# A change to a kernel

A Trainium2 kernel in raw Bass. Each change is traced through the code before it is run; then its result is given, and at the end why.

## The inputs

From the reference program:

~~~python
D_MODEL = 1024
BATCH = 1
SEQ = 256
DEPTH = 2
N_MIXERS = 4
ALPHA = (2 * DEPTH) ** 0.25
BETA = (8 * DEPTH) ** -0.25
LN_EPS = 1e-5
ML_HEADS = 4
ML_DV = D_MODEL // ML_HEADS
ML_DK = ML_DV // 2
ML_CHUNK = 64
ML_IN = 2 * ML_HEADS * ML_DK + 2 * D_MODEL + 4 * ML_HEADS
GLA_HEADS = 4
GLA_DK = D_MODEL // 2 // GLA_HEADS
GLA_DV = D_MODEL // GLA_HEADS
GLA_RANK = 16
GLA_TAU = 16.0
GLA_CHUNK = 32
GLA_IN = 2 * GLA_HEADS * GLA_DK + 2 * D_MODEL + 2 * GLA_RANK
LRU_WIDTH = D_MODEL
LRU_BLOCKS = 4
LRU_BW = LRU_WIDTH // LRU_BLOCKS
CONV_WIDTH = 4
LRU_C = 8.0
LRU_IN = 2 * LRU_WIDTH
MLA_HEADS = 8
MLA_NOPE = 128
MLA_ROPE = 64
MLA_DV = 128
MLA_Q_RANK = 384
MLA_KV_RANK = 256
MLA_IN = MLA_Q_RANK + MLA_KV_RANK + MLA_ROPE
ROPE_THETA = 10000.0
Q_BLOCK = 128
N_EXPERTS = 16
EXPERT_FF = 1024
CAPACITY_FACTOR = 2
N_MLSTM = (DEPTH - 0 + N_MIXERS - 1) // N_MIXERS
N_GLA = (DEPTH - 1 + N_MIXERS - 1) // N_MIXERS
N_LRU = (DEPTH - 2 + N_MIXERS - 1) // N_MIXERS
DEPTH_2 = 1
def setup_inputs(seed=0):
    out = dict(first_inputs(seed))
    for name, value in second_inputs(seed + 1).items():
        if name != "x":
            out[name + "_2"] = value
    return out
def setup_inputs(seed=0):
    import zlib
    import numpy as np
    out = dict(_drawn_inputs(seed))
    spreads = {}
    factors = {'mlstm_norm_g': 8.0,
     'gla_gate_b': 5.401,
     'gla_norm_g': 8.0,
     'attn_norm_2': 7.44,
     'ffn_norm_2': 3.907,
     'conv_b_2': 3.917,
     'final_norm_2': 2.865}
    for name, (base, spread) in spreads.items():
        noise = np.random.default_rng([zlib.crc32(name.encode()), seed]).standard_normal(out[name].shape)
        drawn = base * np.exp(spread * noise) if base else spread * noise
        out[name] = __import__('jax').numpy.asarray(drawn.astype(out[name].dtype))
    for name, factor in factors.items():
        out[name] = (out[name] * factor).astype(out[name].dtype)
    return out
~~~

## The kernel

This version passes the check below. Parts that the changes do not touch are left out, as marked.

~~~python
import math
from contextlib import ExitStack
import numpy as np
import concourse.bass as bass
from concourse import mybir
ALU = mybir.AluOpType
ACT = mybir.ActivationFunctionType
AX = mybir.AxisListType
F32 = mybir.dt.float32
U8 = mybir.dt.uint8
P = 128
S = 256
TT = S // P
D = 1024
KC = D // P
DEPTH = 2
ALPHA = (2 * DEPTH) ** 0.25
LN_EPS = 1e-5
RMS_EPS = 1e-6
BIG = 1e30
H = 4
DK = 128
DV = 256
VW = DV + 1
GLA_TAU = 16.0
RANK = 16
E = 16
CAP = 2 * S // E
EG = P // CAP
NG = E // EG
AH = 16
AD = 64
BUCKETS = 32
MAXDIST = 128
FF = 2816
FB = FF // P
UPT = FF // S
SLOTS = 9
TILE = 4096
TPE = 6
T_MLSTM = 0
T_MOE = [8, 112]
T_GLA = 104
T_QKV = 208
T_WO = 214
T_UP = 216
T_DOWN = T_UP + UPT
N_DOWN = (FB + 3) // 4
LEVELS = [64, 32, 16, 8, 4, 2, 1]
WROW = 3 * P
ROOM = 9392
ROOM_SLOTS = 2
ROOM_FREE = [T_MLSTM + 5, T_GLA + 5]
T_ONCE = [base + SLOTS + ROOM_SLOTS for base in T_MOE]
ONCE = SLOTS + ROOM_SLOTS
def ring_plan():
    slots, before = [], []
    last = {s: None for s in range(SLOTS)}
    for n in range(T_DOWN + N_DOWN):
        layer = next((i for i, base in enumerate(T_MOE) if base <= n < base + E * TPE), None)
        def freed(s):
            if s < SLOTS:
                return -1 if last[s] is None else last[s]
            had = last.get((layer, s))
            return ROOM_FREE[layer] + 0.5 if had is None else had
# ... lines 66 to 73 left out
        last[key] = n
    return slots, before
SLOT_OF, TILE_BEFORE = ring_plan()
def constants():
# ... lines 78 to 80 left out
    after = np.where(i[:, None] > i[None, :], BIG, 0).astype(np.float32)
    before = np.where(i[:, None] < i[None, :], BIG, 0).astype(np.float32)
    slots = np.tile(np.arange(1, CAP + 1, dtype=np.float32), (P, 1))
# ... lines 84 to 90 left out
    half = BUCKETS // 2
# ... lines 92 to 97 left out
def build(nc, t, out):
    with ExitStack() as ctx:
        build_in(nc, t, out, ctx)
def build_in(nc, t, out, ctx):
    def sem(name):
        return ctx.enter_context(nc.semaphore(name))
    def sbuf(name, cols, dt=F32):
        return ctx.enter_context(nc.sbuf_tensor(name, [P, cols], dt))
# ... lines 106 to 129 left out
    def rooms(*sizes):
        at, got = 0, []
        for n in sizes:
            got.append(room[:, at:at + n])
            at += n
        assert at <= ROOM, at
        return got
# ... lines 137 to 170 left out
    A = gb_t[:, :].rearrange("p (s h t) -> p s h t", s=TT, h=H)
# ... lines 172 to 175 left out
    ROUNDS, FIRST_ROUND = (4, 6), 8
# ... lines 177 to 211 left out
    CONV_ORDER = [0] + [i + 1 - j for i in range(1, UPT, 2) for j in range(2)]
    conv = conv_t.rearrange("p (b n s) -> p b n s", b=2, s=S)
    conv_cols = convw_t.rearrange("p (j n) -> p j n", j=4)
# ... lines 215 to 217 left out
    PAIRS = FB // 2
    spare = ring[:, SLOT_OF[T_UP + UPT - 1] * TILE:(SLOT_OF[T_UP + UPT - 1] + 1) * TILE]
    assert SLOT_OF[T_UP + UPT - 1] not in SLOT_OF[T_DOWN:]
    left_sums = {1: xT_t[:, 0:PAIRS * P], 2: spare[:, 0:PAIRS * P], 3: conv_t[:, 0:PAIRS * P],
                 4: spare[:, PAIRS * P:2 * PAIRS * P]}
    def left_block(tt, odd):
        return ffh[:, odd::2, tt * P:(tt + 1) * P]
    def left_sum(x):
        return left_sums[x].rearrange("p (n s) -> p n s", s=P)
    def right_block(i, odd, half):
        rows = min(4, FB - 4 * i)
        w = ring[:, SLOT_OF[T_DOWN + i] * TILE:SLOT_OF[T_DOWN + i] * TILE + rows * D]
        return w.rearrange("p (k n) -> p k n", k=rows)[:, odd::2, 512 * half:512 * (half + 1)]
    STEPS = (1, 2, 3, 6, 5, 7, 4)
    V_MLSTM, O_MLSTM, V_GLA, QK_GLA, O_GLA, V_ATT, Q_ATT, K_ATT, O_ATT = range(9)
    UPS = range(9, 9 + UPT // 2)
    T_BLOCK = (T_MLSTM + 2, T_MLSTM + 6, T_GLA, T_GLA + 2, T_GLA + 6, T_QKV, T_QKV + 2, T_QKV + 4, T_WO,
               *range(T_UP + 1, T_DOWN, 2))
    OUTPUTS, TURNED = (O_MLSTM, O_GLA, O_ATT), (QK_GLA, Q_ATT, K_ATT, *UPS)
    HALF = KC // 2
    BLOCK_BANKS = [{1: a, 2: b, 3: c, 6: a, 5: d, 7: a, 4: b} for a, b, c, d in (
        (0, 1, 2, 3), (4, 5, 6, 7), (0, 1, 2, 3), (2, 3, 0, 1), (4, 5, 6, 7), (4, 5, 6, 7), (0, 1, 2, 3), (4, 5, 6, 7),
        (4, 5, 6, 7), *(((0, 1, 2, 3) if u % 2 == 0 else (4, 5, 6, 7)) for u in UPS))]
    SUMS_OF = (0, 1, 2, 2, 3, 4, 4, 4, 5, *(6 for _ in UPS))
    sums_room = {2: gb_t[:, :], 4: room[:, 6144:6144 + 2048]}
    def tokens_block(tt, second):
        return xT[:, HALF * second:HALF * (second + 1), tt * P:(tt + 1) * P]
    def tokens_sum(u, x):
        r = sums_room.get(SUMS_OF[u], acc_t[:, :])
        return r[:, 512 * (x - 1):512 * x].rearrange("p (k s) -> p k s", s=P)
    def weight_block(u, second, columns):
        w = slot(T_BLOCK[u] + (1 - columns if u in OUTPUTS else columns)).rearrange("p (k n) -> p k n", k=KC)
        return w[:, HALF * second:HALF * (second + 1)]
    def product_done(eng, u, x, k=HALF - 1):
        if x == 4 or (x == 5 and u in OUTPUTS):
            eng.wait_ge(tile_used, T_BLOCK[u] + (1 if x == 5 else 2))
        else:
            counts = {1: 1, 2: 2, 3: 3 + k, 6: 7, 5: 8, 7: 8 if u in OUTPUTS else 9}
            eng.wait_ge(out_done, sum(8 if v in OUTPUTS else 9 for v in range(u)) + counts[x])
    PS = [ctx.enter_context(nc.psum_tensor(f"bank{i}", [P, 512], F32)) for i in range(8)]
    bias_dram = nc.dram_tensor("bias_rows_dram", (AH, WROW), F32, kind="Internal")
# ... lines 259 to 337 left out
    taps_done, conv_done, ff_silu, ff_ready = sem("taps_done"), sem("conv_done"), sem("ff_silu"), sem("ff_ready")
# ... lines 339 to 341 left out
    left_ready, down_step, sums_taken = sem("left_ready"), sem("down_step"), sem("sums_taken")
# ... lines 343 to 345 left out
    def slot(n):
        s = SLOT_OF[n]
        if s < SLOTS:
            return ring[:, s * TILE:(s + 1) * TILE]
        at = ROOM - (SLOTS + ROOM_SLOTS - s) * TILE
        return room[:, at:at + TILE]
    def tile_rows(n):
        if n in T_ONCE:
            return once_rows
        return [slot(n)[:, k * D:(k + 1) * D] for k in range(4)]
    def landings(n):
        twice = range(T_UP, T_DOWN)
        return 16 * sum(2 if m in twice else 1 for m in range(n + 1) if SLOT_OF[m] == SLOT_OF[n])
    def arrived(pe, n):
        pe.wait_ge(landed[SLOT_OF[n]], landings(n))
    class Chain:
        def __init__(self, eng, s):
            self.eng, self.s, self.n = eng, s, 0
        def link(self, ins):
            self.n += 1
            ins.then_inc(self.s, 1)
            self.eng.wait_ge(self.s, self.n)
    N_LEVELS = len(LEVELS) + 1
    def moved(ap, offset, *dims):
        return bass.AP(ap.tensor, ap.offset + offset, [ap.ap[0], *dims])
    def reversed_tiles(ap, n):
        return moved(ap, P - 1, [P, n], [-1, P])
    U_X0, U_Y0, U_M0, U_X1, U_Y1, U_M1, U_ATT, U_FFN, U_OUT = range(9)
    def tokens_count(use, tt):
        if use == U_ATT:
            return TT * (use - 1) + 2 * (tt + 1)
        return TT * (use - 1 + (use >= U_ATT)) + tt + 1
    def pieces_before(layer):
        return 4 * layer
    HEAD_NORMS, LAYER_NORMS, RMS_NORMS = (0, 3), (1, 2, 4, 5), (6, 7, 8)
    def root_count(n, tt):
        if n in (LAYER_NORMS[3], RMS_NORMS[0]):
            return TT * LAYER_NORMS[3] + 2 * tt + (1 if n == LAYER_NORMS[3] else 2)
        return TT * n + tt + 1
    def var_count(n, tt):
        return TT * n + tt + 1
    block = ctx.enter_context(nc.Block())
    @block.sync
    def _(sp):
        def free(n):
            if TILE_BEFORE[n] is not None:
                sp.wait_ge(tile_used, TILE_BEFORE[n] + 1)
                if TILE_BEFORE[n] in [T_BLOCK[u] for u in OUTPUTS]:
                    sp.wait_ge(weights_summed[4], HALF * (T_BLOCK.index(TILE_BEFORE[n]) + 1))
            elif SLOT_OF[n] >= SLOTS:
                sp.wait_ge(tokens_ready, tokens_count(U_Y0 if n < T_GLA else U_Y1, TT - 1))
        def load(n, src, dst=None):
            free(n)
            sp.dma_start(slot(n) if dst is None else dst, src).then_inc(landed[SLOT_OF[n]], 16)
        def columns(n, w, first, count):
            v = w.rearrange("(k p) n -> p k n", p=P)
            for j in range(count):
                load(n + j, v[:, :, first + 512 * j:first + 512 * (j + 1)],
                     slot(n + j).rearrange("p (k n) -> p k n", k=KC))
        def out_columns(n, w):
            v = w.rearrange("(k p) n -> p k n", p=P)
            for j in (1, 0):
                load(n + 1 - j, v[:, :, 512 * j:512 * (j + 1)], slot(n + 1 - j).rearrange("p (k n) -> p k n", k=KC))
        def experts(layer):
            ws = [t[w][layer].rearrange("e (p r k) n -> e r p (k n)", p=P, k=4)
                  for w in ("moe_w_gate", "moe_w_up", "moe_w_down")]
            for i in range(E * TPE):
                e, c = divmod(i, TPE)
                n, src = T_MOE[layer] + i, ws[c // 2][e, c % 2]
                if n in T_ONCE:
                    sp.wait_ge(logits_part, layer + 1)
                    sp.dma_start(gb_t[:, :], src[:, 0:2 * D]).then_inc(once_landed, 16)
                    for k in (2, 3):
                        sp.dma_start(once_rows[k], src[:, k * D:(k + 1) * D]).then_inc(once_landed, 16)
                elif i < E * TPE - 1:
                    load(n, src)
                else:
                    dst, src = (x.rearrange("p (k n) -> p k n", k=4) for x in (slot(n), src))
                    free(n)
                    sp.dma_start(dst[:, :, 0:512], src[:, :, 0:512]).then_inc(last_columns_landed, 16)
                    sp.dma_start(dst[:, :, 512:D], src[:, :, 512:D]).then_inc(landed[SLOT_OF[n]], 16)
        for tt in range(TT):
            sp.dma_start(x_tok[:, tt], t["x"][0, tt * P:(tt + 1) * P]).then_inc(x_landed[tt], 16)
# ... lines 429 to 477 left out
    def _(pool):
        def row(dst, src, s):
            pool.dma_start(dst, src.partition_broadcast(P)).then_inc(s, 16)
        def norm_rows(g, b):
            row(gain_row, g, rows_landed)
            row(bias_row, b, rows_landed)
# ... lines 484 to 499 left out
        def output_gate(layer, part):
            pool.wait_ge(piece_out, pieces_before(layer) + 2 + part)
            pool.wait_ge(gain_landed, 16 * (layer + 1))
            c = slice(512 * min(part, 1), 512 * min(part, 1) + 512)
            for i in (range(TT) if part == 0 else (part - 1,)):
                last = nc.gpsimd.tensor_tensor(gate[:, i, c], gate[:, i, c], ng_t[:, c], ALU.mult)
            last.then_inc(gate_ready, 1)
        def first_weight_sums(u):
            for j in range(2):
                arrived(pool, T_BLOCK[u] + j)
            for k in range(HALF):
                a, b = weight_block(u, 0, 1)[:, k], weight_block(u, 0, 0)[:, k]
                nc.gpsimd.tensor_tensor(a, a, b, ALU.subtract).then_inc(weights_summed[1], 1)
        def last_weight_sums(u):
            for x, second in ((3, 0), (4, 1)):
                for k in range(HALF):
                    product_done(pool, u, x - 2)
                    pool.wait_ge(weights_summed[2], HALF * u + k + 1)
                    a, b = weight_block(u, 1, 1)[:, k], weight_block(u, second, 0)[:, k]
                    nc.gpsimd.tensor_tensor(b, a, b, ALU.subtract).then_inc(weights_summed[x], 1)
        def moe_small(layer, u_moe):
            for tt in range(TT):
                pool.wait_ge(tokens_ready, tokens_count(u_moe, tt))
                nc.gpsimd.tensor_copy(x_perm[:, tt], x_tok[:, tt].rearrange("p (n k) -> p k n", k=KC)
                                      ).then_inc(perm_ready, 1)
            rows = [t["ln_g"][layer, 1], t["ln_b"][layer, 1], t["attn_norm_2"][0]]
            for i in range(ROUNDS[layer] // 2):
                pool.dma_start(norm_blocks[8 * i:8 * i + 8], rows[i].rearrange("(n p) -> n p", p=P)
                               ).then_inc(blocks_landed, 16)
# ... lines 529 to 554 left out
        HS = H * S
# ... lines 556 to 592 left out
        def bias_of(g):
            if g >= 2:
                pool.wait_ge(max_done, 4 * (g - 1))
            src = bass.AP(bias_dram, 4 * g * WROW, [[1, P], [WROW, 4], [1, S]])
            pool.dma_start(bias_flip[:, g % 2], src).then_inc(bias_landed[g % 2], 16)
        for g in range(2):
            bias_of(g)
# ... lines 600 to 612 left out
    def _(pe):
        mm = nc.tensor.matmul
        turn = nc.tensor.transpose
        def keep_busy(n, bank, left=consts[:, 0:P], right=consts[:, 0:S]):
            for _ in range(n):
                mm(bank[:, 0:right.shape[-1]], left, right, start=True, stop=True, skip_group_check=True)
        def turn_only(src, use, i):
            if use == U_X0:
                pe.wait_ge(x_landed[i], 16)
                pe.wait_ge(ident_landed, 16)
            else:
                pe.wait_ge(tokens_ready, tokens_count(use, i))
            for k in range(KC):
                if k == 4 and use in (U_Y0, U_Y1):
                    pe.wait_ge(heads_act, TT * (use == U_Y1) + i + 1)
                last = turn(PS[2 * i + k // 4][:, (k % 4) * P:(k % 4 + 1) * P], src[:, i, k * P:(k + 1) * P], ident)
                if k % 4 == 3:
                    last.then_inc(tr_done, 1)
        def turned_bank(use, b):
            if b < 3:
                pe.wait_ge(tr_act, 3 * use + b + 1)
            else:
                pe.wait_ge(tr_dve, use + 1)
        def turned_tile(use, i):
            pe.wait_ge(tr_act, 3 * use + 2 + i)
            if i == 1:
                pe.wait_ge(tr_dve, use + 1)
        def transposes(src, use, between=0):
            for i in range(TT):
                turn_only(src, use, i)
                if i == 0:
                    keep_busy(between, PS[3])
        def projected(i):
            pe.wait_ge(proj_act, i + 1)
            pe.wait_ge(proj_dve, i + 1)
        def piece(layer, n, p, bank, chunks=range(KC)):
            if p % 2 == 0 and chunks[0] == 0:
                arrived(pe, n)
# ... lines 651 to 661 left out
        def block_product(u, x):
            left, second, columns = {
                1: (tokens_block(0, 0), 0, 0), 2: (tokens_block(0, 1), 1, 0), 3: (tokens_sum(u, 4), 1, 1),
                6: (tokens_sum(u, 2), 1, 1), 5: (tokens_sum(u, 1), 0, 1), 7: (tokens_sum(u, 3), 0, 0),
                4: (tokens_block(1, 1), 1, 0)}[x]
            made = {4: 4, 5: 1, 6: 2, 7: 3}
            w = weight_block(u, second, columns)
            if x in (1, 2, 3):
                arrived(pe, T_BLOCK[u] + (1 - columns if u in OUTPUTS else columns))
            if x == 3:
                pe.wait_ge(blocks_summed, 4 * SUMS_OF[u] + 3)
            elif x == 6:
                pe.wait_ge(out_taken, 9 * u + 1)
            elif x == 7:
                pe.wait_ge(blocks_summed, 4 * SUMS_OF[u] + 4)
                pe.wait_ge(out_taken, 9 * u + 4)
            for k in range(HALF):
                if x in made:
                    pe.wait_ge(weights_summed[made[x]], HALF * u + k + 1)
                bank, first = PS[BLOCK_BANKS[u][x]], x not in (6, 7) and k == 0
                if u in TURNED:
                    for c in range(4):
                        last = mm(bank[:, c * P:(c + 1) * P], w[:, k, c * P:(c + 1) * P], left[:, k],
                                  start=(first and c == 0), stop=(k == HALF - 1), skip_group_check=True)
                else:
                    last = mm(bank[:, :], left[:, k], w[:, k], start=first, stop=(k == HALF - 1),
                              skip_group_check=True)
                if x == 3 or k == HALF - 1:
                    if x == 4:
                        last.then_inc(tile_used, 1 if u in OUTPUTS else 2)
                    else:
                        last.then_inc(tile_used if x == 5 and u in OUTPUTS else out_done, 1)
        def block_project(u, use=None, src=acc):
            if use is not None:
                turn_only(src, use, 0)
# ... lines 697 to 707 left out
        def mlstm():
# ... lines 709 to 722 left out
            pe.wait_ge(small_landed[1], 32)
            mm(PS[7][0:AH, 0:S], rel_T, dist_hot, start=True, stop=True).then_inc(relb_done, 1)
            pe.wait_ge(small_landed[0], 32)
            pe.wait_ge(gates_zero, 1)
# ... lines 727 to 776 left out
            def head_sums(h):
# ... lines 778 to 790 left out
                last.then_inc(num_done, 1)
            def gate_piece(p, first, last):
                if p >= 2 and first == 0:
                    pe.wait_ge(piece_out, p - 1)
                piece(0, T_MLSTM + 4 + p // 2, p, PS[5 + 2 * (p % 2)], range(first, last))
# ... lines 796 to 810 left out
        def gla():
# ... lines 812 to 840 left out
            for x in (3, 6, 5, 7, 4):
                block_product(QK_GLA, x)
            def fill(first, last):
                while first < last:
                    n, k = first // KC, first % KC
                    stop = min(KC, k + last - first)
                    if k == 0 and n >= 2:
                        pe.wait_ge(piece_out, pieces_before(1) + n - 1)
                    piece(1, T_GLA + 4 + n // 2, n, PS[n % 2], range(k, stop))
                    first += stop - k
# ... lines 851 to 886 left out
        def moe(layer, use):
# ... lines 888 to 917 left out
            def gather(g, quarter):
                for k in (2 * quarter, 2 * quarter + 1):
                    at = (2 * (quarter // 2) + k % 2) * P
                    for tt in range(TT):
                        last = mm(PS[quarter % 2][:, at:at + P], x_perm[:, tt, k, :],
                                  sels[g][:, tt], start=(tt == 0), stop=(tt == TT - 1))
                last.then_inc(xin_done, 1)
            for e in range(E):
                g, j = divmod(e, EG)
                n, m = n0 + e, m0 + g
                def tile(c):
                    if base + TPE * e + c in T_ONCE:
                        pe.wait_ge(once_landed, 48 * (layer + 1))
                    else:
                        arrived(pe, base + TPE * e + c)
                    return tile_rows(base + TPE * e + c)
                def up_products(c, r, bank):
                    if e == E - 1 and c == 2:
                        keep_busy(4, PS[0])
# ... lines 937 to 1009 left out
        def attention():
# ... lines 1011 to 1028 left out
            def turn_probs(h):
                pe.wait_ge(p_first, h + 1)
                if h >= 2:
                    pe.wait_ge(pt_copied[h % 2], h // 2)
                b, pr = PS[6 + h % 2], probs[:, h % 6]
                for c in range(3):
                    if c == 1:
                        pe.wait_ge(p_second, h + 1)
                    last = turn(b[:, c * P:(c + 1) * P], pr[:, c * P:(c + 1) * P], ident)
                last.then_inc(pt_done, 1)
            def values(pair):
# ... lines 1040 to 1043 left out
                for tt in range(TT):
                    for h in (2 * pair, 2 * pair + 1):
                        r = slice(AD * (h % 2), AD * (h % 2 + 1))
                        b, pT = PS[pair % 2], probsT[:, h % 2]
                        last = mm(b[r, tt * P:S], av[:, tt, h * AD:(h + 1) * AD],
                                  pT[:, 0:S] if tt == 0 else pT[:, S:S + P], start=(tt == 0), stop=(tt == 1),
                                  skip_group_check=True)
                        if tt == 1:
                            last.then_inc(o_done, 1)
# ... lines 1053 to 1059 left out
                turn_probs(2 * pair)
                turn_probs(2 * pair + 1)
            values(AH // 2 - 1)
            pe.wait_ge(o_copied, AH // 2)
            block_project(O_ATT)
        def ffn():
            turn_only(acc, U_FFN, 0)
            arrived(pe, T_UP)
            w = slot(T_UP).rearrange("p (k n) -> p k n", k=KC)
            for tt in range(TT):
                for c in range(4):
                    at = (c % 2) * S + tt * P
                    if (tt, c) == (0, 3):
                        turn_only(acc, U_FFN, 1)
                    for k in range(KC):
                        if c == 0 and k % 4 == 0:
                            turned_bank(U_FFN, 2 * tt + k // 4)
                        last = mm(PS[c // 2][:, at:at + P], w[:, k, c * P:(c + 1) * P], xT[:, k, tt * P:(tt + 1) * P],
                                  start=(k == 0), stop=(k == KC - 1), skip_group_check=True)
            last.then_inc(tile_used, 1)
            pe.wait_ge(small_landed[4], 64)
            for j in range(4):
                last = turn(PS[6][:, j * 2 * FB:(j + 1) * 2 * FB], conv_rows[:, j, :], ident[0:2 * FB, 0:2 * FB])
            last.then_inc(convT_done, 1)
            for u in UPS:
                for x in (1, 2, 3, 6, 5, 7, 4):
                    if (u, x) == (UPS[0], 3):
                        pe.wait_ge(convT_copied, 1)
                    elif (u, x) == (UPS[1], 1):
                        pe.wait_ge(conv_done, 1)
                    block_product(u, x)
            def product(x, left, odd, half, bank, first=True):
                made = {3: 4, 4: 2, 5: 1, 6: 2, 7: 3}
                for i in range(N_DOWN):
                    if x == 1:
                        pe.wait_ge(ff_ready, min(2 * i + 3, UPT))
                        arrived(pe, T_DOWN + i)
                    elif x == 4:
                        pe.wait_ge(right_ready[4], i + 1)
                    elif x in (5, 6, 7):
                        pe.wait_ge(right_ready[made[x]], i + 1)
                    w = right_block(i, odd, half)
                    for r in range(w.shape[1]):
                        p = 2 * i + r
                        last = mm(PS[bank][:, :], left[:, p], w[:, r], start=(first and p == 0), stop=(p == PAIRS - 1),
                                  skip_group_check=True)
                    last.then_inc(down_step, 1)
            pe.wait_ge(out_taken, 9 * UPS[-1] + 6)
            product(1, left_block(0, 0), 0, 0, 6)
            product(2, left_block(0, 1), 1, 0, 7)
            pe.wait_ge(left_ready, 3)
            pe.wait_ge(out_taken, 9 * (UPS[-1] + 1))
            product(3, left_sum(4), 1, 1, 4)
            pe.wait_ge(sums_taken, 1)
            product(6, left_sum(2), 1, 1, 6, first=False)
            product(5, left_sum(1), 0, 1, 5)
            pe.wait_ge(left_ready, 4)
            pe.wait_ge(sums_taken, 4)
            product(7, left_sum(3), 0, 0, 6, first=False)
            product(4, left_block(1, 1), 1, 0, 7)
        pe.sem_inc(turned, 1)
        pe.sem_inc(comb_done, 1)
        mlstm()
        moe(0, U_M0)
        gla()
        moe(1, U_M1)
        attention()
        ffn()
    @block.scalar
    def _(act):
        f = nc.scalar.activation
        chain = Chain(act, act_seq)
        link = chain.link
        def copy_turned(use, tt):
            for b in ((0, 1), (2,))[tt]:
                act.wait_ge(tr_done, 4 * use + b + 1)
                half = 4 * (b % 2)
                f(xT[:, half:half + 4, tt * P:(tt + 1) * P], PS[b][:, :].rearrange("p (k n) -> p k n", k=4), ACT.Copy
                  ).then_inc(tr_act, 1)
        def copy_transposes(use):
            for tt in range(TT):
                copy_turned(use, tt)
        def take_gate(first, n, bank, fn):
            act.wait_ge(piece_done, first + n + 1)
            c = slice((n // 2) * 512, (n // 2 + 1) * 512)
            if n == 0:
                f(gate[:, 0, c], bank[:, :], ACT.Copy).then_inc(piece_out, 1)
            elif n >= 2:
                f(gate[:, n % 2, c], bank[:, :], fn).then_inc(piece_out, 1)
            else:
                act.wait_ge(piece_out, first + n)
                f(gate[:, 0, c], gate[:, 0, c], fn)
                f(gate[:, 1, c], bank[:, :], fn).then_inc(piece_out, 1)
        def root(norm, tt, heads=1):
            c = slice(tt * heads, (tt + 1) * heads)
            act.wait_ge(var_ready, var_count(norm, tt))
            f(deviation[:, c], meanvar[:, c, 1], ACT.Sqrt, bias=ln_eps).then_inc(root_done, 1)
        def scale_heads(layer, tt):
            m = TT * layer + tt
            act.wait_ge(heads_gated, m + 1)
            act.wait_ge(heads_inv, m + 1)
            for h in range(H // 2, H):
                last = f(acc[:, tt, h * DV:(h + 1) * DV], PS[5 + 2 * tt][:, (h % 2) * DV:(h % 2 + 1) * DV], ACT.Identity,
                         scale=inv_spread[:, tt * H + h:tt * H + h + 1])
            last.then_inc(heads_act, 1)
        def exp_ahead():
            f(small[:, 250:251], ones[:, 0:1], ACT.Exp)
        def roots(norm, heads=1):
            for tt in range(TT):
                root(norm, tt, heads)
        def mlstm():
# ... lines 1171 to 1177 left out
            act.wait_ge(gates_done, 1)
            f(gates_all, PS[4][:, 0:S], ACT.Identity, bias=gate_bias).then_inc(gates_biased, 1)
            act.wait_ge(gates_split, 1)
            link(f(row_soft, PS[6][0:H, :], ACT.Abs))
            link(f(row_soft, row_soft, ACT.Exp, scale=-1.0))
            f(row_soft, row_soft, ACT.Ln, bias=1.0).then_inc(gate_soft, 1)
            act.wait_ge(tile_used, T_MLSTM + 2)
            f(kT[:, 0:512], PS[2][:, :], ACT.Copy).then_inc(proj_act, 1)
# ... lines 1186 to 1216 left out
        def gla():
# ... lines 1218 to 1224 left out
            link(f(acc_t[:, :], acc_t[:, :], ACT.Exp, scale=-1.0))
            f(acc_t[:, :], acc_t[:, :], ACT.Ln, bias=1.0).then_inc(z_soft, 1)
            for i in range(4 * N_LEVELS):
                x, key = (i // 2) % 2, i % 2
# ... lines 1229 to 1246 left out
        def moe(layer, use):
# ... lines 1248 to 1261 left out
            for e in range(E):
                g, j = divmod(e, EG)
                n, m = n0 + e, m0 + g
                if j == 0:
                    for half in range(2):
                        act.wait_ge(xin_done, 4 * m + 2 * half + 1)
                        f(xin_t[:, 512 * half:512 * half + S], PS[0][:, S * half:S * (half + 1)], ACT.Copy
                          ).then_inc(xin_act, 1)
                act.wait_ge(tile_used, base + TPE * e + 2)
                act.wait_ge(hid_done, n + 1)
                f(silu_g, PS[2][:, 0:S], ACT.Silu).then_inc(silu_done, 1)
                act.wait_ge(turned, n + 2)
                act.wait_ge(comb_done, 2 * n + 1)
# ... lines 1275 to 1287 left out
        def rms_root(u, tt):
            c, r = slice(tt, tt + 1), slice(2 + tt, 3 + tt)
            act.wait_ge(x_sum, TT * u + tt + 1)
            link(f(acc[:, tt], x_tok[:, tt], ACT.Square, accum_out=square_sum[:, c]))
            f(deviation[:, r], square_sum[:, c], ACT.Sqrt, scale=1.0 / D, bias=rms_eps).then_inc(root_done, 1)
        def attention():
            rms_root(0, 1)
            copy_turned(U_ATT, 1)
            def exps(h):
                act.wait_ge(max_done, h + 1)
                c, pr = 2 * (h % 6), probs[:, h % 6]
                f(pr[:, 0:P], pr[:, 0:P], ACT.Exp, bias=neg_max[:, c:c + 1], scale=-1.0,
                  accum_out=prob_sum[:, c:c + 1])
                f(pr[:, P:P + S], pr[:, P:P + S], ACT.Exp, bias=neg_max[:, c + 1:c + 2], scale=-1.0,
                  accum_out=prob_sum[:, c + 1:c + 2]).then_inc(probs_exp, 1)
            def copy_heads(pair):
                act.wait_ge(o_done, 2 * pair + 2)
                f(xT[:, pair, :], PS[pair % 2][:, 0:S], ACT.Copy).then_inc(o_copied, 1)
            exps(0)
            exps(1)
            for h in range(0, AH, 2):
                if h + 2 < AH:
                    exps(h + 2)
                if h >= 2:
                    copy_heads(h // 2 - 1)
                if h + 2 < AH:
                    exps(h + 3)
                act.wait_ge(pt_done, h + 1)
                if h >= 2:
                    act.wait_ge(o_done, h - 1)
                f(reversed_tiles(probsT[:, 0], 3), PS[6][:, 0:3 * P].rearrange("p (c n) -> p c n", n=P), ACT.Copy
                  ).then_inc(pt_copied[0], 1)
            copy_heads(AH // 2 - 1)
        def ffn():
            for tt in range(TT):
                rms_root(1, tt)
                copy_turned(U_FFN, tt)
            act.wait_ge(convT_done, 1)
            f(convw_t, PS[6][:, 0:8 * FB], ACT.Copy).then_inc(convT_copied, 1)
            act.wait_ge(convT_copied, 1)
            for s, i in enumerate(CONV_ORDER):
                if s == 0:
                    act.wait_ge(tile_used, T_UP + 1)
                else:
                    act.wait_ge(out_taken, 9 * UPS[(s - 1) // 2] + (7 if s % 2 else 9))
                if s >= 2:
                    act.wait_ge(ff_ready, s - 1)
                for c in range(4):
                    n = 2 * i + c % 2 + FB * (c // 2)
                    src = PS[c // 2][:, (c % 2) * S:(c % 2 + 1) * S] if s == 0 else pre[s % 2][:, c]
                    last = f(conv[:, s % 2, c], src, ACT.Identity, scale=conv_cols[:, 2, n:n + 1],
                             bias=conv_cols[:, 3, n:n + 1])
                last.then_inc(taps_done, 1)
                act.wait_ge(conv_done, s + 1)
                f(conv[:, s % 2, 0:2], conv[:, s % 2, 0:2], ACT.Silu).then_inc(ff_silu, 1)
            f(small[:, 250:251], ones[:, 0:1], ACT.Sqrt, bias=rms_eps)
            for i, (tt, j) in enumerate(((0, 0), (0, 1), (1, 1), (1, 0))):
                c = slice(512 * j, 512 * (j + 1))
                act.wait_ge(final_sum, i + 1)
                f(acc[:, tt, c], x_tok[:, tt, c], ACT.Square, accum_out=half_squares[:, 2 * tt + j:2 * tt + j + 1]
                  ).then_inc(final_square, 1)
                if i == 1:
                    final_deviation(0)
            final_deviation(1)
        def final_deviation(tt):
            act.wait_ge(final_total, tt + 1)
            f(deviation[:, 2 + tt:3 + tt], square_sum[:, tt:tt + 1], ACT.Sqrt, scale=1.0 / D, bias=rms_eps
              ).then_inc(final_root, 1)
        act.sem_inc(silu_done, 1)
        mlstm()
        moe(0, U_M0)
        gla()
        moe(1, U_M1)
        attention()
        ffn()
    @block.vector
    def _(dve):
        v = nc.vector
        chain = Chain(dve, dve_seq)
        link = chain.link
        def copy_transposes(use):
            dve.wait_ge(tr_done, 4 * use + 4)
            v.tensor_copy(xT[:, 4:8, P:S], PS[3][:, :].rearrange("p (k n) -> p k n", k=4)).then_inc(tr_dve, 1)
        def head_norm(layer, tt, src):
            n0, m = tt * H, TT * layer + tt
            dve.wait_ge(gate_ready, 3 * layer + 2 + tt)
            for h in range(H):
                last = v.scalar_tensor_tensor(PS[4 + 2 * tt + h // 2][:, (h % 2) * DV:(h % 2 + 1) * DV], src(h),
                                              meanvar[:, n0 + h, 0:1], gate[:, tt, h * DV:(h + 1) * DV],
                                              ALU.subtract, ALU.mult)
# ... lines 1378 to 1408 left out
        def left_and_right_sums(u):
            v.tensor_tensor(tokens_sum(u, 1), tokens_block(1, 0), tokens_block(1, 1), ALU.add).then_inc(blocks_summed, 1)
            dve.wait_ge(blocks_summed, 4 * SUMS_OF[u] + 1)
            v.tensor_tensor(tokens_sum(u, 2), tokens_sum(u, 1), tokens_block(0, 0), ALU.subtract).then_inc(blocks_summed, 1)
            dve.wait_ge(blocks_summed, 4 * SUMS_OF[u] + 2)
            v.tensor_tensor(tokens_sum(u, 4), tokens_block(0, 1), tokens_sum(u, 2), ALU.subtract).then_inc(blocks_summed, 1)
            v.tensor_tensor(tokens_sum(u, 3), tokens_block(0, 0), tokens_block(1, 0), ALU.subtract
                            ).then_inc(blocks_summed, 1)
        def second_weight_sums(u):
            for k in range(HALF):
                dve.wait_ge(weights_summed[1], HALF * u + k + 1)
                product_done(dve, u, 3, k)
                a, b = weight_block(u, 1, 1)[:, k], weight_block(u, 0, 1)[:, k]
                v.tensor_tensor(a, a, b, ALU.subtract).then_inc(weights_summed[2], 1)
        def stream(tt, j):
            return x_tok[:, tt, j * 512:(j + 1) * 512]
        def add_product(u, number, x, tt, j, scale=None, op=ALU.add):
            product_done(dve, u, x)
            if number > 1:
                dve.wait_ge(out_taken, 9 * u + number - 1)
            bank = PS[BLOCK_BANKS[u][x]]
            if scale is None:
                last = v.tensor_tensor(stream(tt, j), stream(tt, j), bank[:, :], op)
            else:
                last = v.scalar_tensor_tensor(stream(tt, j), stream(tt, j), scale, bank[:, :], ALU.mult, op)
            last.then_inc(out_taken, 1)
        def take_value(u, number, x, tt, j, op=ALU.add):
            product_done(dve, u, x)
            if number > 1:
                dve.wait_ge(out_taken, 9 * u + number - 1)
            bank, tokens, scale = PS[BLOCK_BANKS[u][x]][:, :], slice(tt * P, (tt + 1) * P), None
            if u == V_ATT:
                to = av[:, tt, 512 * j:512 * (j + 1)]
            elif u in TURNED:
                bank = bank.rearrange("p (c n) -> p c n", n=P)
                if u == QK_GLA:
                    to = (kT if j else qT).rearrange("p (c n) -> p c n", n=S)[:, :, tokens]
                    scale = None if j else DK ** -0.5
                elif u == Q_ATT:
                    to, scale = aqk[:, 4 * j:4 * (j + 1), tokens][:, :, ::-1], -AD ** -0.5
                elif u == K_ATT:
                    to = aqk[:, 8 + 4 * j:8 + 4 * (j + 1), tokens]
                else:
                    to = pre[j][:, :, tokens]
            else:
                to, bank = v_aug[:, tt, 2 * j:2 * (j + 1), 0:DV], bank.rearrange("p (h w) -> p h w", w=DV)
            if op is None:
                last = v.tensor_copy(to, bank) if scale is None else v.tensor_scalar(to, bank, scale, None, ALU.mult)
            elif scale is None:
                last = v.tensor_tensor(to, to, bank, op)
            else:
                last = v.scalar_tensor_tensor(to, bank, scale if op == ALU.add else -scale, to, ALU.mult, ALU.add)
            last.then_inc(out_taken, 1)
        def first_values(u):
            take_value(u, 1, 1, 0, 0, None)
            take_value(u, 2, 2, 0, 0)
            second_weight_sums(u)
            take_value(u, 3, 3, 0, 1, None)
        def middle_values(u):
            take_value(u, 4, 6, 0, 1)
            take_value(u, 5, 5, 0, 1)
            take_value(u, 6, 5, 1, 1, None)
            take_value(u, 7, 7, 1, 1)
            take_value(u, 8, 7, 1, 0, None)
        def last_values(u):
            take_value(u, 9, 4, 1, 0, ALU.subtract)
        def residual_norm(use, u):
# ... lines 1476 to 1508 left out
            def along(ap, d):
                r = ap[:, d * S:(d + 1) * S]
                return r if d == 0 else r[:, ::-1]
# ... lines 1512 to 1541 left out
            def weigh(h):
                dve.wait_ge(decay_done, h + 1)
                dve.wait_ge(scores_done, h + 1)
                w, sc = decay[:, h % 2], PS[6]
                for d, c, n, q in ((0, 0, 256, 0), (0, 256, 128, 384), (1, 0, 128, 0), (1, 128, 256, 256)):
                    last = v.tensor_tensor(w[:, d, c:c + n], w[:, d, c:c + n], sc[:, q:q + n], ALU.mult)
                last.then_inc(weights_done, 1)
# ... lines 1549 to 1617 left out
            def scale(m):
                x = m % 2
                if m >= 2:
                    dve.wait_ge(prod_done, m - 1)
                for w in range(2):
                    dve.wait_ge(decays_exp, 2 * m + w + 1)
                    c = w * H * S + 512 * x
                    v.tensor_tensor(qk_dec[:, w, 512 * x:512 * (x + 1)], qkT_t[:, c:c + 512],
                                    PS[4 + 2 * x + w][:, :], ALU.mult).then_inc(scaled_done, 1)
# ... lines 1627 to 1653 left out
                def out_of(h):
                    return PS[4 + 2 * tt + h // 2][:, (h % 2) * DV:(h % 2 + 1) * DV]
# ... lines 1656 to 1667 left out
        def rms(u, tt, gain):
            n = 2 + tt
            dve.wait_ge(root_done, root_count(RMS_NORMS[u], tt))
            link(v.reciprocal(inv_spread[:, n:n + 1], deviation[:, n:n + 1]))
            if tt == 0:
                dve.wait_ge(*((rows_written, sum(ROUNDS)), (rows_landed, 32 * 2 + 16), (gain_landed, 48))[u])
            v.scalar_tensor_tensor(acc[:, tt], x_tok[:, tt], inv_spread[:, n:n + 1], gain,
                                   ALU.mult, ALU.mult).then_inc(tokens_ready, 1)
        def moe(layer, use):
            copy_transposes(use)
            dve.wait_ge(logits_done, layer + 1)
            v.tensor_reduce(row_max_r, PS[1][:, 0:TT * E].rearrange("p (t e) -> p t e", t=TT), AX.X, ALU.max,
                            negate=True).then_inc(router_max, 1)
            dve.wait_ge(aff_exp, layer + 1)
            link(v.reciprocal(inv_sum_r, row_sum_r))
# ... lines 1683 to 1695 left out
            def select(g, of):
                for tt in range(TT):
                    last = v.tensor_tensor(
                        sels[g][:, tt].rearrange("p (e c) -> p e c", c=CAP),
                        slot_ids.unsqueeze(1).to_broadcast([P, EG, CAP]),
                        of[:, tt * E + g * EG:tt * E + (g + 1) * EG].unsqueeze(2).to_broadcast([P, EG, CAP]),
                        ALU.is_equal)
                return last
# ... lines 1704 to 1707 left out
            for e in range(E):
                g, j = divmod(e, EG)
                n, m = n0 + e, m0 + g
                if j == 0:
                    for half in range(2):
                        dve.wait_ge(xin_done, 4 * m + 2 * half + 2)
                        v.tensor_copy(xin_t[:, 512 * half + S:512 * half + 2 * S], PS[1][:, S * half:S * (half + 1)]
                                      ).then_inc(xin_dve, 1)
# ... lines 1716 to 1766 left out
        def attention():
# ... lines 1768 to 1771 left out
            for u in (V_ATT, Q_ATT, K_ATT):
                first_values(u)
                middle_values(u)
                last_values(u)
            def maxima(h):
                dve.wait_ge(s_done, h + 1)
                dve.wait_ge(bias_landed[(h // 4) % 2], 16 * (h // 8 + 1))
                if h >= 6:
                    dve.wait_ge(pt_done, h - 5)
                b, c, pr = PS[2 + h % 4], 2 * (h % 6), probs[:, h % 6]
                for at, n, j in ((0, P, c), (P, S, c + 1)):
                    last = v.tensor_tensor_reduce(pr[:, at:at + n], b[:, at:at + n],
                                                  bias_flip[:, (h // 4) % 2, h % 4, S - n:S], 1.0, 3e38,
                                                  ALU.add, ALU.min, neg_max[:, j:j + 1])
                last.then_inc(max_done, 1)
            def scale(h):
                dve.wait_ge(probs_exp, h + 1)
                c, pr = 2 * (h % 6), probs[:, h % 6]
                v.reciprocal(inv_prob[:, c:c + 2], prob_sum[:, c:c + 2]).then_inc(inv_ready, 1)
                dve.wait_ge(inv_ready, h + 1)
                v.tensor_scalar(pr[:, 0:P], pr[:, 0:P], inv_prob[:, c:c + 1], None, ALU.mult).then_inc(p_first, 1)
            for h in range(4):
                maxima(h)
            scale(0)
            scale(1)
            for pair in range(AH // 2):
                h = 2 * pair
                if pair + 2 < AH // 2:
                    maxima(h + 4)
                    maxima(h + 5)
                if pair + 1 < AH // 2:
                    scale(h + 2)
                dve.wait_ge(pt_done, h + 2)
                if pair >= 1:
                    dve.wait_ge(o_done, h)
                v.tensor_copy(reversed_tiles(probsT[:, 1], 3), PS[7][:, 0:3 * P].rearrange("p (c n) -> p c n", n=P)
                              ).then_inc(pt_copied[1], 1)
                if pair + 1 < AH // 2:
                    scale(h + 3)
            dve.wait_ge(o_copied, AH // 2)
            add_to_stream(1, bias_row)
        def ffn():
            copy_transposes(U_FFN)
            dve.wait_ge(convT_copied, 1)
            def convolve(s):
                i = CONV_ORDER[s]
                dve.wait_ge(taps_done, s + 1)
                for back in (1, 2):
                    for c in range(4):
                        n = 2 * i + c % 2 + FB * (c // 2)
                        u = PS[c // 2][:, (c % 2) * S:(c % 2 + 1) * S - back] if s == 0 else pre[s % 2][:, c, 0:S - back]
                        dst = conv[:, s % 2, c, back:S]
                        last = v.scalar_tensor_tensor(dst, u, conv_cols[:, 2 - back, n:n + 1], dst, ALU.mult, ALU.add)
                    if back == 1:
                        link(last)
                last.then_inc(conv_done, 1)
            def gated(s):
                i = CONV_ORDER[s]
                dve.wait_ge(ff_silu, s + 1)
                dve.wait_ge(conv_done, s + 1)
                v.tensor_tensor(ffh[:, 2 * i:2 * i + 2, :], conv[:, s % 2, 0:2], conv[:, s % 2, 2:4], ALU.mult
                                ).then_inc(ff_ready, 1)
            dve.wait_ge(tr_act, 3 * U_FFN + 3)
            dve.wait_ge(tr_dve, U_FFN + 1)
            left_and_right_sums(UPS[0])
            convolve(0)
            for g, u in enumerate(UPS):
                dve.wait_ge(conv_done, 2 * g + 1)
                take_value(u, 1, 1, 0, 0, None)
                gated(2 * g)
                take_value(u, 2, 2, 0, 0)
                second_weight_sums(u)
                take_value(u, 3, 3, 0, 1, None)
                middle_values(u)
                convolve(2 * g + 1)
                last_values(u)
                gated(2 * g + 1)
                convolve(2 * g + 2)
            gated(UPT - 1)
            dve.wait_ge(ff_ready, UPT)
            dve.wait_ge(tile_used, T_UP + UPT)
            v.tensor_tensor(left_sum(1), left_block(1, 0), left_block(1, 1), ALU.add).then_inc(left_ready, 1)
            dve.wait_ge(left_ready, 1)
            v.tensor_tensor(left_sum(2), left_sum(1), left_block(0, 0), ALU.subtract).then_inc(left_ready, 1)
            dve.wait_ge(left_ready, 2)
            v.tensor_tensor(left_sum(4), left_block(0, 1), left_sum(2), ALU.subtract).then_inc(left_ready, 1)
            v.tensor_tensor(left_sum(3), left_block(0, 0), left_block(1, 0), ALU.subtract).then_inc(left_ready, 1)
            for i in range(N_DOWN):
                arrived(dve, T_DOWN + i)
                v.tensor_tensor(right_block(i, 0, 1), right_block(i, 0, 1), right_block(i, 0, 0), ALU.subtract
                                ).then_inc(right_ready[1], 1)
            final_norm()
        def final_norm():
            def step(x, i=N_DOWN - 1):
                dve.wait_ge(down_step, N_DOWN * STEPS.index(x) + i + 1)
            taken = 0
            def add(tt, j, bank, op=ALU.add):
                nonlocal taken
                c = slice(512 * j, 512 * (j + 1))
                if taken:
                    dve.wait_ge(sums_taken, taken)
                taken += 1
                v.tensor_tensor(x_tok[:, tt, c], x_tok[:, tt, c], PS[bank][:, :], op).then_inc(sums_taken, 1)
            def added():
                dve.wait_ge(sums_taken, taken)
                dve.sem_inc(final_sum, 1)
            def total(tt):
                dve.wait_ge(final_square, 2 * tt + 2)
                v.tensor_tensor(square_sum[:, tt:tt + 1], half_squares[:, 2 * tt:2 * tt + 1],
                                half_squares[:, 2 * tt + 1:2 * tt + 2], ALU.add).then_inc(final_total, 1)
            def scale(tt, j):
                c = slice(512 * j, 512 * (j + 1))
                v.scalar_tensor_tensor(acc[:, tt, c], x_tok[:, tt, c], inv_spread[:, 2 + tt:3 + tt], ng_t[:, c],
                                       ALU.mult, ALU.mult).then_inc(final_rows, 1)
# ... lines 1886 to 1889 left out
            added()
            for i in range(N_DOWN):
                step(3, i)
                dve.wait_ge(right_ready[1], i + 1)
                v.tensor_tensor(right_block(i, 1, 1), right_block(i, 1, 1), right_block(i, 0, 1), ALU.subtract
                                ).then_inc(right_ready[2], 1)
            step(3)
            add(0, 1, 4)
            for i in range(N_DOWN):
                dve.wait_ge(right_ready[2], i + 1)
                v.tensor_tensor(right_block(i, 0, 0), right_block(i, 1, 1), right_block(i, 0, 0), ALU.subtract
# ... lines 1901 to 1935 left out
_INS = ["x", "mlstm_w_in", "mlstm_gate_b", "mlstm_norm_g", "mlstm_w_out", "gla_w_in", "gla_gate_w",
# ... lines 1937 to 1939 left out
def kernel(**inputs):
# ... lines 1941 to 1946 left out
    tensors = {name: nc.dram_tensor(f"in_{name}", a.shape, mybir.dt.from_np(a.dtype), kind="ExternalInput").ap()
               for name, a in arrays.items()}
    out = nc.dram_tensor("out_x", (1, S, D), F32, kind="ExternalOutput").ap()
# ... lines 1950 to 1953 left out
~~~

## The check

Each version is built for the chip and then run in the instruction-level simulator with its race detector on. The run must end, and the outputs must be finite and agree with the reference within bounds. A version can fail by a data race, a semaphore race, a deadlock, NaN or inf, wrong values, a read of memory that it has not written, or a refusal by the build. The simulator fills memory that was never written with NaN and refuses most reads of bytes that still belong to an earlier tile.

## Change 1, to the kernel above

~~~diff
--- before.py
+++ after.py
@@ -1090,20 +1090,22 @@
                     block_product(u, x)
             def product(x, left, odd, half, bank, first=True):
                 made = {3: 4, 4: 2, 5: 1, 6: 2, 7: 3}
-                for i in range(N_DOWN):
+                blocks = [(i, r) for i in range(N_DOWN) for r in range(right_block(i, odd, half).shape[1])]
+                if x == 1:
+                    blocks.append(blocks.pop(UPT - 2))
+                for i, r in blocks:
+                    p, w = 2 * i + r, right_block(i, odd, half)
                     if x == 1:
-                        pe.wait_ge(ff_ready, min(2 * i + 3, UPT))
+                        pe.wait_ge(ff_ready, CONV_ORDER.index(p) + 1)
                         arrived(pe, T_DOWN + i)
-                    elif x == 4:
+                    elif x == 4 and r == 0:
                         pe.wait_ge(right_ready[4], i + 1)
-                    elif x in (5, 6, 7):
+                    elif x in (5, 6, 7) and r == 0:
                         pe.wait_ge(right_ready[made[x]], i + 1)
-                    w = right_block(i, odd, half)
-                    for r in range(w.shape[1]):
-                        p = 2 * i + r
-                        last = mm(PS[bank][:, :], left[:, p], w[:, r], start=(first and p == 0), stop=(p == PAIRS - 1),
-                                  skip_group_check=True)
-                    last.then_inc(down_step, 1)
+                    last = mm(PS[bank][:, :], left[:, p], w[:, r], start=(first and (i, r) == blocks[0]),
+                              stop=((i, r) == blocks[-1]), skip_group_check=True)
+                    if r == w.shape[1] - 1:
+                        last.then_inc(down_step, 1)
             pe.wait_ge(out_taken, 9 * UPS[-1] + 6)
             product(1, left_block(0, 0), 0, 0, 6)
             product(2, left_block(0, 1), 1, 0, 7)
@@ -1335,11 +1337,12 @@
                 for c in range(4):
                     n = 2 * i + c % 2 + FB * (c // 2)
                     src = PS[c // 2][:, (c % 2) * S:(c % 2 + 1) * S] if s == 0 else pre[s % 2][:, c]
-                    last = f(conv[:, s % 2, c], src, ACT.Identity, scale=conv_cols[:, 2, n:n + 1],
-                             bias=conv_cols[:, 3, n:n + 1])
-                last.then_inc(taps_done, 1)
-                act.wait_ge(conv_done, s + 1)
-                f(conv[:, s % 2, 0:2], conv[:, s % 2, 0:2], ACT.Silu).then_inc(ff_silu, 1)
+                    f(conv[:, s % 2, c], src, ACT.Identity, scale=conv_cols[:, 2, n:n + 1],
+                      bias=conv_cols[:, 3, n:n + 1]).then_inc(taps_done, 1)
+                if s % 2 == 0:
+                    for done in range(max(s - 1, 0), s + 1):
+                        act.wait_ge(conv_done, done + 1)
+                        f(conv[:, done % 2, 0:2], conv[:, done % 2, 0:2], ACT.Silu).then_inc(ff_silu, 1)
             f(small[:, 250:251], ones[:, 0:1], ACT.Sqrt, bias=rms_eps)
             for i, (tt, j) in enumerate(((0, 0), (0, 1), (1, 1), (1, 0))):
                 c = slice(512 * j, 512 * (j + 1))
@@ -1813,17 +1816,19 @@
         def ffn():
             copy_transposes(U_FFN)
             dve.wait_ge(convT_copied, 1)
-            def convolve(s):
+            def convolve(s, between=None):
                 i = CONV_ORDER[s]
-                dve.wait_ge(taps_done, s + 1)
                 for back in (1, 2):
                     for c in range(4):
+                        dve.wait_ge(taps_done, 4 * s + c + 1 if s else 4)
                         n = 2 * i + c % 2 + FB * (c // 2)
                         u = PS[c // 2][:, (c % 2) * S:(c % 2 + 1) * S - back] if s == 0 else pre[s % 2][:, c, 0:S - back]
                         dst = conv[:, s % 2, c, back:S]
                         last = v.scalar_tensor_tensor(dst, u, conv_cols[:, 2 - back, n:n + 1], dst, ALU.mult, ALU.add)
                     if back == 1:
                         link(last)
+                        if between is not None:
+                            last_values(between)
                 last.then_inc(conv_done, 1)
             def gated(s):
                 i = CONV_ORDER[s]
@@ -1838,16 +1843,16 @@
             for g, u in enumerate(UPS):
                 dve.wait_ge(conv_done, 2 * g + 1)
                 take_value(u, 1, 1, 0, 0, None)
-                gated(2 * g)
+                second_weight_sums(u)
                 take_value(u, 2, 2, 0, 0)
-                second_weight_sums(u)
+                for s in range(max(2 * g - 1, 0), 2 * g + 1):
+                    gated(s)
                 take_value(u, 3, 3, 0, 1, None)
                 middle_values(u)
-                convolve(2 * g + 1)
-                last_values(u)
-                gated(2 * g + 1)
+                convolve(2 * g + 1, between=u)
                 convolve(2 * g + 2)
-            gated(UPT - 1)
+            for s in (UPT - 2, UPT - 1):
+                gated(s)
             dve.wait_ge(ff_ready, UPT)
             dve.wait_ge(tile_used, T_UP + UPT)
             v.tensor_tensor(left_sum(1), left_block(1, 0), left_block(1, 1), ALU.add).then_inc(left_ready, 1)
~~~

### Trace

1. Hunks in order.
 - PE `product`: flat list `blocks` of (i, r). For x == 1 one entry moves to the end. It touches the `ff_ready` waits, the `right_ready` waits, start/stop and the place of the `down_step` increments.
 - ACT `ffn`: `taps_done` rises once per tap instruction, and the Silu for s is deferred to even s.
 - DVE `convolve`: `taps_done` waits per c, plus an optional `last_values(between)` after the first link.
 - DVE main loop: `second_weight_sums` moves before take 2, `gated(2g-1)` and `gated(2g)` come between takes 2 and 3, and two gated calls end it.

2. Constants. FB = 22, UPT = 11, PAIRS = 11, N_DOWN = 6, UPS = 9..13. CONV_ORDER = [0,2,1,4,3,6,5,8,7,10,9].

3. Does the flat list cover each pair once? `rows = min(4, FB - 4 * i)` gives two blocks for i = 0..4 and one for i = 5, so p = 0..10. `blocks.pop(UPT - 2)` is pop(9), which is (4,1), p = 9. The x = 1 order is 0..8, 10, 9. All eleven are present, and left and right use the same p.

4. Does each wait cover its left operand? `left_block(0, 0)` at p is ffh row 2p. `gated(s)` writes rows 2i and 2i+1 with i = CONV_ORDER[s], then raises `ff_ready` to s+1. p = 0 waits 1, p = 1 waits 3, p = 2 waits 2, p = 8 waits 8, p = 10 waits 10, p = 9 waits 11. Each is exact. Product 2 has no such wait but is issued after the wait of 11, which covers rows 2p+1 too.

5. Accumulation and `down_step`. Start is set only at blocks[0] = (0,0), and stop at the last entry. Start clears the bits of bank 6 once, so p = 9 adds last. For product 6, `first=False` suppresses start as before. Increments come at r = shape-1: for x = 1 after (0,1),(1,1),(2,1),(3,1),(5,0),(4,1), still six. A wait on the full count of product 1 is met only by its last matmul, since the Trainium skill (TensorE page) states that matmuls complete in program order. A per-i wait inside product 1 would now mean other blocks; the start of `final_norm` is partly left out. The printed per-i wait is `step(3, i)`, on product 3, whose order stays natural. The first overwrite of `right_block(i, 0, 0)` in the printed lines follows `step(3)`, after all of product 1.

6. The `r == 0` conditions. For x = 5, 6, 7 or 4 each i has r = 0 first, so r = 1 follows that wait on the same queue. x = 4 with r = 1 falls to `elif x in (5, 6, 7)`, which is false. No wait is lost.

7. Banks for product 1 and 2. u = 13 has banks {1:4, 2:5, 3:6, 6:4, 5:7, 7:4, 4:5}. `out_taken` of 9*13+6 covers the reads of banks 6 and 7. Take 9 now runs inside `convolve(9)`, reading bank 5, while PE may already write 6. Bank 4 is written only after 9*14. Disjoint.

8. `taps_done`. After ACT step s the count is 4(s+1). In `convolve(s)` the expression parses as `(4*s + c + 1) if s else 4`. For s = 1 it waits 5,6,7,8; for s = 10, 41..44. ACT is FIFO and is the only printed incrementer, so each value names one tap instruction. For s = 0, ACT and DVE both read PS[0] and PS[1]; could they collide? The wait of 4 holds DVE until all four ACT reads are complete. PE writes those banks at u = 10 only after `conv_done` 1.

9. First trips. `convolve(0)` gives conv_done 1, ACT Silu 0 gives ff_silu 1. g = 0: take 1, weight sums, take 2, gated(0) with ff_silu 1, takes 3..8. ACT taps(1) wait out_taken 88, met by take 7, and write conv[1] from pre[1]. `convolve(1, between=9)` proceeds, takes 9 after the link, then gives conv_done 2. ACT has moved to s = 2: out_taken 90 and ff_ready 1, both met without needing conv_done 2. `convolve(2)` gives conv_done 3. ACT runs Silu 1 and 2.

10. Middle trip g = 2, u = 11. On entry conv_done is 5. gated(3), gated(4) need ff_silu 4 and 5, issued by ACT at s = 4 after conv_done 4 and 5. ACT taps(4) needed ff_ready 3, which came from gated(2) in g = 1. Taps(5) need ff_ready 4, from gated(3) in this trip, before convolve(5). Taps(6) need ff_ready 5, from gated(4). No cycle. Last trip: gated(7), gated(8), convolve(9) and convolve(10); taps(10) wait ff_ready 9, met by gated(8). Then ACT does Silu 9 and 10, and gated(9), gated(10) end at 11.

11. Is conv overwritten while in use? Taps(s) write conv[s%2] after `ff_ready, s - 1`, meaning gated(s-2) is complete; that in turn waited for Silu(s-2) and conv_done. Deferred Silu(1) touches conv[1] while `convolve(2)` touches conv[0]. `left_sum(3)` in conv_t follows `dve.wait_ge(ff_ready, UPT)`.

12. Is pre overwritten by the moved take 9? Take 9 updates pre[0] (`take_value(u, 9, 4, 1, 0, ...)`), while convolve of odd s reads pre[1]. Take 1 of the next u writes pre[0] after `conv_done, 2 * g + 1`, and convolve(2g) had waited for all four taps. Take 3 writes pre[1]; convolve(2g-1) had waited for its taps also, so ACT's reads are finished. Take 8 to take 9 is guarded by `out_taken` 9u+8.

13. The read-after-write between back = 1 and back = 2. The Trainium skill's VectorE page warns that the drain does not make this safe. `link(last)` increments and waits before `last_values`, so the back = 2 instructions read completed data. `last` is reassigned in the back = 2 loop, so conv_done rides on its c = 3 instruction.

14. Moved `second_weight_sums`: can it wait on PE work that needs take 2? It waits `weights_summed[1]` (Pool, whose `first_weight_sums` waits for arrivals) and product 3 step k. Product 3 uses bank c and waits for no take of its own u. Product 6 needs take 1, already issued. Product 4, which restarts bank b, follows product 7's wait on 9u+4, so take 2 has read bank b. Take 2 still waits for 9u+1 before updating pre[0].

15. Does PE or Pool stall on gated? Before product 1 none of their printed `ffn` waits uses ff_ready. Bank reuse u to u+2 is covered by product 7 of u+1 waiting 9(u+1)+4. Pool's last sums wait for products 1 and 2 and weights_summed[2], unchanged in count. Part of Pool's code is left out.

16. Weighing. Counts, buffers and order close everywhere traced. The riskiest new access is the tap write of conv two steps ahead of the Silu, closed by `act.wait_ge(ff_ready, s - 1)`; next is the late p = 9 matmul, closed by `CONV_ORDER.index(p) + 1`. The residual risk is in left-out `final_norm` lines. The forecast is a pass.

Verdict before the run: it passes the check (chance of passing: 92 in 100).

### Result

The version passed the check. It also gave the right result on a Trainium2 chip.

## Why change 1 passed

A near version failed with a data race:

~~~text
PsumBankConflict: PSUM bank conflict (core 0): DVE READ(bank0) and the earlier Activation READ(bank0) both use PSUM bank 0, partitions 0-31, and nothing orders them: the earlier instruction is Activation instruction #310 and engine DVE is only synchronized with Activation instructions through #309.
Prior Instruction I-7757 : ACT Activation out=[dt.float32@phase_room_set+5888:[[9392, 128], [1, 256]]] in=[dt.float32@bank0_set+256:[[512, 128], [1, 256]], dt.float32@phase_room_set+7813:[[9392, 128], [1, 1]], dt.float32@phase_room_set+7769:[[9392, 128], [1, 1]], 0] func=ActivationFunctionType.Identity  update:S[taps_done]++1
[cut]
~~~

From that version to this one:

~~~diff
--- before.py
+++ after.py
@@ -1821,5 +1821,5 @@
                 for back in (1, 2):
                     for c in range(4):
-                        dve.wait_ge(taps_done, 4 * s + c + 1)
+                        dve.wait_ge(taps_done, 4 * s + c + 1 if s else 4)
                         n = 2 * i + c % 2 + FB * (c // 2)
                         u = PS[c // 2][:, (c % 2) * S:(c % 2 + 1) * S - back] if s == 0 else pre[s % 2][:, c, 0:S - back]
~~~

The easiest place to break was `convolve(0)`. ACT now increments `taps_done` after each tap instruction, and at s == 0 both ACT and DVE read the pre-activations directly from `PS[c // 2]`. Values c = 0 and 1 share bank 0; c = 2 and 3 share bank 1. A per-c wait orders the `conv` data but not the bank.

The near version waited `4 * s + c + 1`. At s == 0 and c == 0 that is 1, so DVE could read bank 0 while ACT's c == 1 tap was still reading it. The message names this pair: `in=[dt.float32@bank0_set+256` is the c == 1 source, Activation instruction #310, while DVE is synchronized only through #309, the c == 0 tap.

`4 * s + c + 1 if s else 4` makes every c of s == 0 wait for all four taps. For s >= 1 the source is `pre` in SBUF, so no PSUM bank is shared and the finer waits suffice. The kernel before the change put its single increment on the last tap and waited `s + 1`, which gave the same protection.

The rule comes from the message and from the Trainium skill's PSUM page, which says that ScalarE and VectorE reads of one bank and quadrant collide even as read against read. The near version on a chip: not run.

The trace in hindsight. The forecast was right. Step 8 decided it: it asked whether the two engines' reads of `PS[0]` and `PS[1]` could collide at s == 0, and closed that with the wait of 4, the very expression the near version lacked. The recounted `taps_done` values (4 for s = 0, 5 to 8 for s = 1, 41 to 44 for s = 10), the `CONV_ORDER` waits, `out_taken` 88, 90, 123 and 126, and the six `down_step` increments agree with the code. Steps 5 and 15 left doubts on cut lines of `final_norm` and Pool; the passing run settles them for the check, and the chip run gave the right result.

To carry over. When a completion count is split so that a second engine can start after each of several instructions, check whether those instructions' PSUM operands share a bank with what the second engine reads. If they do, and nothing else orders the accesses, wait for every access to that bank and quadrant, reads included.
